# Reworking the start-up of the first feed-forward half: first RMS norm, transposed-tile copies, first tail weight split and PE fill

A Trainium2 kernel in raw Bass, reviewed for correctness before it was run.

## The reference

~~~python
import math
import jax, jax.numpy as jnp
from jax import lax
import numpy as np
D_MODEL = 1024
BATCH = 1
SEQ = 1024
DEPTH = 1
HEAD_DIM = 64
POOL_WINDOWS = (2, 4, 8, 16)
POOL_GROUP_DIM = D_MODEL // 16
POOL_DIM = len(POOL_WINDOWS) * POOL_GROUP_DIM
ATTN_GROUPS = ((128, 1), (512, 4), (2048, 16))
N_ATTN_HEADS = (D_MODEL - POOL_DIM) // HEAD_DIM
HEADS_PER_GROUP = N_ATTN_HEADS // len(ATTN_GROUPS)
ATTN_DIM = N_ATTN_HEADS * HEAD_DIM
D_MIX = POOL_DIM + ATTN_DIM
D_IN = POOL_DIM + 3 * ATTN_DIM
D_FF = 64 * int(math.ceil(8 * D_MODEL / (3 * 64)))
RMS_EPS = 1e-6
kernel_name = "hymba_pool_dilated_alibi_macaron"
def alibi_slopes():
    s = np.array([2.0 ** (-8.0 * (i + 1) / N_ATTN_HEADS) for i in range(N_ATTN_HEADS)], np.float32)
    return jnp.asarray(s)
def rmsnorm(x, g):
    xf = x.astype(jnp.float32)
    y = xf * lax.rsqrt(jnp.mean(xf * xf, axis=-1, keepdims=True) + RMS_EPS)
    return (y * g.astype(jnp.float32)).astype(x.dtype)
def swiglu(h, w_gate, w_up, w_down):
    return (jax.nn.silu(h @ w_gate) * (h @ w_up)) @ w_down
def pool_mixer(u, w_lin, scale):
    B, S, _ = u.shape
    G = len(POOL_WINDOWS)
    uf = u.astype(jnp.float32).reshape(B, S, G, POOL_GROUP_DIM)
    csum = jnp.concatenate([jnp.zeros((B, 1, G, POOL_GROUP_DIM), jnp.float32),
                            jnp.cumsum(uf, axis=1)], axis=1)
    t = jnp.arange(S)
    outs = []
    for g, w in enumerate(POOL_WINDOWS):
        lo = jnp.clip(t - w // 2, 0, S)
        hi = jnp.clip(t - w // 2 + w, 0, S)
        cg = csum[:, :, g]
        win_sum = jnp.take(cg, hi, axis=1) - jnp.take(cg, lo, axis=1)
        mean = win_sum / (hi - lo).astype(jnp.float32)[None, :, None]
        outs.append(mean - uf[:, :, g])
    y = jnp.stack(outs, axis=2).astype(u.dtype)
    y = jnp.einsum('bsgc,gce->bsge', y, w_lin)
    return y.reshape(B, S, POOL_DIM) * scale
def dilated_window_attention(q, k, v, window, dilation, slopes):
    B, S, H, Dh = q.shape
    n_side = (window // 2) // dilation
    blk = n_side
    L = S // dilation
    nb = -(-L // blk)
    Lp = nb * blk
    def to_sub(a):
        return a.reshape(B, L, dilation, H, Dh).transpose(0, 2, 1, 3, 4).reshape(B * dilation, L, H, Dh)
    def windows(a):
        a = jnp.pad(to_sub(a), ((0, 0), (blk, Lp - L + blk), (0, 0), (0, 0)))
        a = a.reshape(-1, nb + 2, blk, H, Dh)
        return jnp.concatenate([a[:, :-2], a[:, 1:-1], a[:, 2:]], axis=2)
    qs = jnp.pad(to_sub(q), ((0, 0), (0, Lp - L), (0, 0), (0, 0))).reshape(-1, nb, blk, H, Dh)
    kw, vw = windows(k), windows(v)
    rel = jnp.arange(3 * blk)[None, :] - blk - jnp.arange(blk)[:, None]
    key_idx = (jnp.arange(nb)[:, None] - 1) * blk + jnp.arange(3 * blk)[None, :]
    valid = (jnp.abs(rel) <= n_side)[None] & ((key_idx >= 0) & (key_idx < L))[:, None, :]
    dist = (jnp.abs(rel) * dilation).astype(jnp.float32)
    bias = -slopes.astype(jnp.float32)[:, None, None] * dist[None]
    s = jnp.einsum('znqhd,znkhd->znhqk', qs, kw).astype(jnp.float32) * (Dh ** -0.5)
    s = jnp.where(valid[None, :, None], s + bias[None, None], -jnp.inf)
    m = jnp.max(s, axis=-1, keepdims=True)
    p = jnp.exp(s - m)
    den = jnp.sum(p, axis=-1)
    o = jnp.einsum('znhqk,znkhd->znqhd', p, vw.astype(jnp.float32))
    den_t = jnp.swapaxes(den, 2, 3)
    o = o / den_t[..., None]
    lse = jnp.swapaxes(m[..., 0], 2, 3) + jnp.log(den_t)
    def from_sub(a):
        a = a.reshape((B, dilation, Lp) + a.shape[3:])[:, :, :L]
        a = jnp.swapaxes(a, 1, 2)
        return a.reshape((B, S) + a.shape[3:])
    return from_sub(o), from_sub(lse)
def attention_mixer(q, k, v):
    B, S = q.shape[:2]
    slopes = alibi_slopes()
    outs, lses = [], []
    for gi, (window, dilation) in enumerate(ATTN_GROUPS):
        hs = slice(gi * HEADS_PER_GROUP, (gi + 1) * HEADS_PER_GROUP)
        o, lse = dilated_window_attention(q[:, :, hs], k[:, :, hs], v[:, :, hs],
                                          window, dilation, slopes[hs])
        outs.append(o)
        lses.append(lse)
    alpha = jax.nn.softmax(jnp.stack(lses, axis=0), axis=0)
    o = jnp.concatenate([outs[g] * alpha[g][..., None] for g in range(len(ATTN_GROUPS))], axis=2)
    return o.reshape(B, S, ATTN_DIM).astype(q.dtype)
def setup_inputs(seed: int = 0) -> dict:
    key = jax.random.key(seed)
    ks = jax.random.split(key, 20)
    f32 = jnp.float32
    def nrm(k, shape, fan_in):
        return jax.random.normal(k, shape, f32) * (fan_in ** -0.5)
    def gain(k, n):
        return 1.0 + 0.02 * jax.random.normal(k, (DEPTH, n), f32)
    return {
        "x": jax.random.normal(ks[0], (BATCH, SEQ, D_MODEL), f32),
        "g_ffn1_pre": gain(ks[1], D_MODEL),
        "w1_gate": nrm(ks[2], (DEPTH, D_MODEL, D_FF), D_MODEL),
        "w1_up": nrm(ks[3], (DEPTH, D_MODEL, D_FF), D_MODEL),
        "w1_down": nrm(ks[4], (DEPTH, D_FF, D_MODEL), D_FF),
        "g_ffn1_post": gain(ks[5], D_MODEL),
        "g_mix_pre": gain(ks[6], D_MODEL),
        "w_in": nrm(ks[7], (DEPTH, D_MODEL, D_IN), D_MODEL),
        "w_pool_lin": nrm(ks[8], (DEPTH, len(POOL_WINDOWS), POOL_GROUP_DIM, POOL_GROUP_DIM), POOL_GROUP_DIM),
        "pool_scale": gain(ks[9], POOL_DIM),
        "w_out": nrm(ks[10], (DEPTH, D_MIX, D_MODEL), D_MIX),
        "g_mix_post": gain(ks[11], D_MODEL),
        "g_ffn2_pre": gain(ks[12], D_MODEL),
        "w2_gate": nrm(ks[13], (DEPTH, D_MODEL, D_FF), D_MODEL),
        "w2_up": nrm(ks[14], (DEPTH, D_MODEL, D_FF), D_MODEL),
        "w2_down": nrm(ks[15], (DEPTH, D_FF, D_MODEL), D_FF),
        "g_ffn2_post": gain(ks[16], D_MODEL),
    }
def reference(x, g_ffn1_pre, w1_gate, w1_up, w1_down, g_ffn1_post, g_mix_pre, w_in,
              w_pool_lin, pool_scale, w_out, g_mix_post, g_ffn2_pre, w2_gate, w2_up,
              w2_down, g_ffn2_post):
    B, S, _ = x.shape
    for l in range(DEPTH):
        x = x + 0.5 * rmsnorm(swiglu(rmsnorm(x, g_ffn1_pre[l]), w1_gate[l], w1_up[l], w1_down[l]),
                              g_ffn1_post[l])
        h = rmsnorm(x, g_mix_pre[l])
        z = h @ w_in[l]
        u = z[..., :POOL_DIM]
        qkv = z[..., POOL_DIM:].reshape(B, S, 3, N_ATTN_HEADS, HEAD_DIM)
        a_pool = pool_mixer(u, w_pool_lin[l], pool_scale[l])
        a_attn = attention_mixer(qkv[:, :, 0], qkv[:, :, 1], qkv[:, :, 2])
        mix = jnp.concatenate([a_pool.astype(x.dtype), a_attn.astype(x.dtype)], axis=-1) @ w_out[l]
        x = x + rmsnorm(mix, g_mix_post[l])
        x = x + 0.5 * rmsnorm(swiglu(rmsnorm(x, g_ffn2_pre[l]), w2_gate[l], w2_up[l], w2_down[l]),
                              g_ffn2_post[l])
    return x
_drawn_inputs = setup_inputs
def setup_inputs(seed=0):
    import zlib
    import numpy as np
    out = dict(_drawn_inputs(seed))
    spreads = {}
    factors = {'g_ffn1_pre': 3.802,
     'g_ffn1_post': 5.631,
     'g_mix_pre': 3.698,
     'pool_scale': 12.003,
     'g_mix_post': 11.96,
     'g_ffn2_pre': 20.5,
     'g_ffn2_post': 36.563}
    for name, (base, spread) in spreads.items():
        noise = np.random.default_rng([zlib.crc32(name.encode()), seed]).standard_normal(out[name].shape)
        drawn = base * np.exp(spread * noise) if base else spread * noise
        out[name] = __import__('jax').numpy.asarray(drawn.astype(out[name].dtype))
    for name, factor in factors.items():
        out[name] = (out[name] * factor).astype(out[name].dtype)
    return out
~~~

## The kernel before

This version passed the check below.

Parts that the change does not touch are left out, as marked.

~~~python
from contextlib import ExitStack
import numpy as np
import concourse.bass as bass
from concourse import mybir
F32 = mybir.dt.float32
F32R = mybir.dt.float32r
ALU = mybir.AluOpType
ACT = mybir.ActivationFunctionType
AX = mybir.AxisListType
P = 128
SEQ, D = 1024, 1024
HALF = SEQ // 2
HT = HALF // P
NT = SEQ // P
DT = D // P
FF = 64 * -(-8 * D // (3 * 64))
HEAD = 64
NGROUP, HPG = 3, 4
POOL_DIM = D // 4
POOL_WINDOWS = (2, 4, 8, 16)
DILATION = (1, 4, 16)
N_HEADS = NGROUP * HPG
SIDE = 64
RMS_EPS = 1e-6
QK_SCALE = HEAD ** -0.5
MASKED = 1e30
NTILES = NGROUP * NT
PAD = max(POOL_WINDOWS) // 2
SLOPES = [float(np.float32(2.0 ** (-8.0 * (i + 1) / N_HEADS))) for i in range(N_HEADS)]
STAT_EXP = 7
POOL_STEPS = 1 + 2 * (2 + 4) + 4 * len(POOL_WINDOWS)
GP, PAIRS, PROD, HALF_D = 10, 11, 7, DT // 2
UNITS = 2 * GP
TAIL0 = 2 * P * GP
TAIL = FF - TAIL0 - P
X_T, Y_T, Z_T = range(3)
FIRST_G = [(X_T, 0), (Y_T, 0), (Z_T, 0)], [(Z_T, 1), (X_T, 1), (Y_T, 1)]
FIRST_M = [(0, 0), (1, 0), (0, 4), (1, 4), (0, 3), (1, 3), (0, 2), (1, 2), (0, 1), (1, 1), (0, 5), (1, 5), (0, 6), (1, 6)]
M_ORDER = FIRST_M + [(n, k) for n in range(2, UNITS) for k in range(PROD)]
M_STEPS = len(M_ORDER)
G_STEPS, D_STEPS = M_STEPS + 6, PAIRS * PROD
M_FRONT = 4
M_AT = {nk: m + 3 if m < M_FRONT else m + 6 for m, nk in enumerate(M_ORDER)}
TAIL_AT = {(X_T, 0): 0, (Y_T, 0): 1, (Z_T, 0): 2, (Z_T, 1): 7, (X_T, 1): 8, (Y_T, 1): 9}
TAIL_BANK = {(X_T, 0): 7, (Y_T, 0): 6, (Z_T, 0): 7, (Z_T, 1): 1, (X_T, 1): 5, (Y_T, 1): 1}
FIRST_STEPS = M_AT[2, 0]
G_BANK = (0, 1, 2, 3, 0, 1, 3)
OP_A11, OP_A12, OP_S2, OP_S3, OP_S1, OP_A22, OP_S4 = range(7)
OP_A21 = OP_S2
X_OP = (OP_A11, OP_S2, OP_S3, OP_S1, OP_A12, OP_A22, OP_S4)
T_AT = {1: 1, 2: 2, 3: 0, 5: 3}
T_USER = (3, 1, 2, 5)
T_LIST = [(0, 0), (0, 1), (1, 0), (0, 2), (1, 2), (0, 3), (1, 1), (1, 3)]\
    + [(n, t) for n in range(2, UNITS) for t in (0, 2, 1, 3)]
T_NO = {nt: i + 1 for i, nt in enumerate(T_LIST)}
POST_LIST = [(0, 1), (0, 2), (0, 3), (1, 1), (1, 2), (1, 3), (0, 4), (1, 4), (0, 5), (1, 5)]\
    + [(n, e) for n in range(2, UNITS) for e in range(1, 6)]
POST_NO = {ne: i + 1 for i, ne in enumerate(POST_LIST)}
POSTS = len(POST_LIST)
TURN2_AFTER = {0: 0, 1: 1, 3: 2, 4: 3}
TURN1_BANK, TURN2_BANK = (6, 0, 2, 4), (2, 0, 2, 6)
S_LIST = [(o, i) for o in (OP_S3, OP_S1, OP_S2, OP_S4) for i in range(HT)]
S_NO = {x: i + 1 for i, x in enumerate(S_LIST)}
N_S = len(S_LIST)
B11, B12, B21, B22 = range(4)
T_DOWN = [(B22,), (B21, "+", B22), (B21, "-", B11), (B12, "-", B22), (B21,), (B11,), (B12,)]
D_BANK = (4, 0, 0, 4, 0, 4, 0)
ON_TOP = (2, 6)
SUM_AT = [sum(1 for t in T_DOWN[:q] if len(t) == 3) for q in range(PROD + 1)]
D_SUMS = SUM_AT[-1] * PAIRS
AHEAD = {4: 0, 6: 1}
U_SUMS = [(0, "+", 1), (2, "+", 1), (2, "-", 0), (0, "+", 3), (3, "-", 1)]
H_OF = (7, 8, 1, 0, 4, 5, 6)
C11, C12, C21, C22 = range(4)
ACT_EVAC = [((C11, -1.0), (C12, 1.0)), ((C21, -1.0),), (), ((C22, 1.0),), (), (), ()]
DVE_EVAC = [(), (), ((C11, "+"), (C21, "+")), ((C12, "+"),), ((C11, "+"),), ((C21, "+"), (C22, "-")), ((C22, "+"),)]
W_GROUPS = [(0, 1), (1, 2), (2, 5), (5, 8), (8, 11)]
SQ1_AT, Z_AT, NEW_AT, SQ2_AT, NORM_AT = (0, 1, 2, 3), (2, 4, 6, 9), (3, 5, 7, 10), (4, 6, 8, 11), (6, 8, 10, 13)
TURN_AT, TURN_BANK, LO_AT, EVAC_AT = (14, 15, 17, 18), (4, 6, 4, 6), (15, 16, 18, 19), (11, 12, 12, 13)
RING, ST = 6, 6
LAST_PARTS = [(slice(0, D),)] * (HT - 1) + [(slice(0, HALF), slice(HALF, D))]
RAW_SLOTS = 4
IN_UNITS = (POOL_DIM + 3 * N_HEADS * HEAD) // P
OUT_UNITS = DT
OUT_TILES = [(0, 1), (2, 3, 4), (5, 6, 7)]
# ... lines 86 to 89 left out
D_SLOT = (1, 2, 0)
LATE = 5
LATE0 = D_STEPS - LATE
LATE_AHEAD = {LATE0 - 3: (LATE0 - 1, LATE0), LATE0 - 2: (LATE0 + 1, LATE0 + 2), LATE0 - 1: (LATE0 + 3,), LATE0: (LATE0 + 4,)}
_groups = [2 + 6 * a + 2 * g + e for g in range(NGROUP) for a in range(3) for e in range(2)]
IN_COLS = [_groups + [0, 1], [0, 1] + _groups]
Q_FFN, Q_MIX = (0, 16), 8
R_FFN, R_MIX = (0, 16), 8
OUT_SQ1, OUT_NEW, OUT_SQ2 = (7, 8, 16, 17, 19), (8, 9, 17, 18, 21), (9, 10, 18, 19, 22)
OUT_NORM, OUT_TURN = (10, 11, 19, 20), (12, 14, 20, 22)
EARLY = len(OUT_SQ1)
FILL, FILL_BANK = (6, 0, 8, 3, 14), (5, 5, 5, 5, 6)
STEPS = NTILES + 3
SCHEDULE = {
    (6, "mid"): [("step", 0)],
    (7, "mid"): [("step", 1)], (8, "mid"): [("step", 2)],
    (8, "end"): [("v", b) for b in range(0, 4)],
    (9, "mid"): [("between", 0)],
    (9, "end"): [("step", 3)],
    (10, "mid"): [("step", 4)], (10, "end"): [("step", 5)],
    (11, "mid"): [("step", 6)], (11, "end"): [("step", 7)],
# ... lines 111 to 119 left out
AFTER_IN = [("nat", 0), ("v", 8), ("wh", 1), ("step", 19), ("wl", 1), ("v", 9), ("pool", 0), ("step", 20), ("v", 10), ("pool", 1),
            ("step", 21), ("xh", 0), ("v", 11), ("pool", 2), ("step", 22), ("xl", 0), ("pool", 3), ("stat", 19),
            ("step", 23), ("unit", 0), ("stat", 20), ("xh", 1), ("step", 24), ("nat", 1), ("step", 25), ("step", 26)]
SCORES_FIRST = 19
LAST_VALUES = 2
HI_AT, LO_AT_ROW = 0, 32
OUT_EARLY = OUT_UNITS - 1
POOL_LO = (5, 6, 7)
V_NO, POOL_NO = (*range(8), 11, 12, 14, 16), (13, 15, 17, 18)
STAT_NO = {8: (1, 0), 9: (1, 1), 19: (2, 0), 20: (2, 1)}
TR_NAT, TR_ROWS, TR_END = (10, 21), 22, 36
SPREAD_IN = {l: (20 + 2 * l, 21 + 2 * l) for l in range(2, OUT_UNITS)}
TR_BANK = [4 + b for b in range(4)] + [7] * 7 + [5, 7] * 5 + [5] + [7, 4, 5, 6] * 3 + [7, 4]
TR_ON_DVE = (1, 3, 4, 5, 7, 10, 11, 16, 21, *range(22, TR_END))
TR_ON_ACT = [b not in TR_ON_DVE for b in range(TR_END)]
# ... lines 135 to 152 left out
def layer_program(nc, io, out, xs1, xs2):
    hd = nc.dram_tensor("hd_dram", (PROD, PAIRS, P, HALF), F32).ap()
    ctx = ExitStack()
    with ctx:
        def sb(name, shape, dt=F32):
            return ctx.enter_context(nc.sbuf_tensor(name, shape, dt))
        def over(kb, name, shape, dt=F32):
            with ExitStack() as st:
                if kb:
                    st.enter_context(nc.sbuf_tensor("in_front_of_" + name, [P, 256 * kb], F32))
                return st.enter_context(nc.sbuf_tensor(name, shape, dt))
        def sem(name):
            return ctx.enter_context(nc.semaphore(name))
# ... lines 166 to 182 left out
        with ExitStack() as st:
            st.enter_context(nc.sbuf_tensor("in_front_of_wins", [P, 4 * D], F32))
            wins = [st.enter_context(nc.sbuf_tensor(f"win{n}", [P, PAD + SEQ], F32)) for n in (0, 1)]
# ... lines 186 to 221 left out
        with ExitStack() as st:
            st.enter_context(nc.sbuf_tensor("in_front_of_probsT", [P, 136 * 256 + 2 * (PAD + SEQ)], F32))
            probsT = st.enter_context(nc.sbuf_tensor("probsT", [P, 2, 2, HPG * P], F32))
# ... lines 225 to 232 left out
        ps = ctx.enter_context(nc.psum_tensor("ps", [P, 8, 512], F32))
# ... lines 234 to 252 left out
        ahead_done = sem("ahead_done")
        y_act = sem("y_act")
        y_dve = sem("y_dve")
        mix_act = sem("mix_act")
        mix_dve = sem("mix_dve")
        mix_fin = sem("mix_fin")
        s3_done = sem("s3_done")
        s14_done = sem("s14_done")
        xcopy_done = sem("xcopy_done")
        tail_in = [sem(f"tail_in{t}") for t in range(3)]
        tail_act = sem("tail_act")
        up_in = sem("up_in")
        tail_done = sem("tail_done")
        pad_done = sem("pad_done")
        shi_done = sem("shi_done")
        slo_done = sem("slo_done")
        ident_in = sem("ident_in")
        const_in = sem("const_in")
        w_pool_in = sem("w_pool_in")
# ... lines 272 to 434 left out
        def _(sp):
# ... lines 436 to 477 left out
            def load_operand(p, d):
                q, j = divmod(d, PAIRS)
                if d >= ST:
                    sp.wait_ge(lo_done, D0[p] + d - ST + 1)
                else:
                    sp.wait_ge(used, G0[p] + G_STEPS - (5 if d < 4 else 4))
                sp.wait_ge(h_out, 16 * PROD * (PAIRS * p + j + 1))
                sp.dma_start(st_op[:, d % ST, 0:HALF], hd[q, j, :, :]).then_inc(st_in[d % ST], 16)
            def load_down(p, b, g):
                j0, j1 = W_GROUPS[g]
                w, cols = io[f"w{p + 1}_down"], slice(b % 2 * HALF, (b % 2 + 1) * HALF)
                if j0 == 0:
                    rows = (P, TAIL)[b // 2]
                    r0 = TAIL0 + b // 2 * P
                    sp.dma_start(wd_block(b, 0)[0:rows, :], w[r0:r0 + rows, cols]).then_inc(wd_in[b][g], 16)
                    return
                dst = wd12[j0 // 5][:, j0 % 5:j0 % 5 + j1 - j0, :] if b == B12 else wd[b][:, j0:j1, :]
                rows = w[2 * P * (j0 - 1):2 * P * (j1 - 1), cols].rearrange("(j h p) c -> h p j c", h=2, p=P)
                sp.dma_start(dst, rows[b // 2]).then_inc(wd_in[b][g], 16)
            def down(p):
                end = G0[p] + G_STEPS
                for d in range(4):
                    load_operand(p, d)
                sp.wait_ge(used, end - 4)
                load_down(p, B22, 0)
                load_down(p, B22, 1)
                load_operand(p, 4)
                load_operand(p, 5)
                sp.wait_ge(used, end - 3)
                for g in (2, 3, 4):
                    load_down(p, B22, g)
                sp.wait_ge(used, end)
                for g in (0, 1):
                    load_down(p, B21, g)
# ... lines 512 to 520 left out
            def load_proj(u, dst, src):
                k = u - IN_U0[0]
                sp.wait_ge(lo_done, D0[0] if k < RAW_SLOTS else u - RAW_SLOTS + 1)
                sp.dma_start(dst(raw[:, k % RAW_SLOTS, :]), src).then_inc(p_loaded[k % RAW_SLOTS], 16)
            def project():
                for hf in (0, 1):
                    for l, col in enumerate(IN_COLS[hf]):
                        load_proj(IN_U0[hf] + l, lambda ap: ap.rearrange("p (a f) -> p a f", a=DT),
                                  io["w_in"].rearrange("(a p) f -> p a f", p=P)[:, :, col * P:(col + 1) * P])
                for n in range(3 * OUT_UNITS):
                    l = n % OUT_UNITS
                    load_proj(OUT_U0 + n, lambda ap: ap, io["w_out"][l * P:(l + 1) * P, :])
            def load_x0(i):
                sp.dma_start(y_tile(i), io["x"][i * P:(i + 1) * P, :]).then_inc(x0_in[i], 16)
            for i in range(HT):
                load_x0(i)
            for t in range(3):
                load_tail(0, t)
            for i in range(HT, NT):
                load_x0(i)
            for ap, name in ((edge[:, :, :], "edge"), (pool_scale[:, :], "pool_scale"), (distance[:, :], "distance")):
                sp.dma_start(ap, io[name]).then_inc(const_in, 16)
            gate_up(0)
            down(0)
            project()
            for t in range(3):
                load_tail(1, t)
            gate_up(1)
            down(1)
            for n, (i, c) in enumerate((i, c) for i in range(HT) for c in LAST_PARTS[i]):
                sp.wait_ge(last_dve, n + 1)
                sp.dma_start(out[HALF + i * P:HALF + (i + 1) * P, c], y1[:, i, c]).then_inc(last_out, 16)
            sp.wait_ge(last_out, 16 * (NT + 1))
        @block.scalar
        def _(act):
            def hi_tail(p, t):
                if p:
                    act.wait_ge(tr_done, TR_END)
                act.wait_ge(tail_in[t], (16, 16, 32)[t] * (p + 1))
                act.activation(tail_w[t][:, 0, :], raw[:, t, :], ACT.Copy).then_inc(hi_done, 1)
            def hi_g(p, m):
                n, k = M_ORDER[m]
                if m >= RING:
                    act.wait_ge(used, g_step(p, *M_ORDER[m - RING]))
                elif p:
                    act.wait_ge(used, G0[1])
                if k in T_AT:
                    act.wait_ge(t_done, len(T_LIST) * p + T_NO[n, T_AT[k]])
                    src = t_tile(n, T_AT[k])
                else:
                    act.wait_ge(u_loaded[unit_slot(n)], 16 * (GP * p + n // 2 + 1))
                    src = w_block(n, {0: B11, 4: B21, 6: B22}[k])
                act.activation(small(m % RING, 0), src, ACT.Copy).then_inc(hi_done, 4 if m == M_FRONT - 1 else 1)
            def hi_d(p, d):
                q, j = divmod(d, PAIRS)
                hi = d_ops(p, d)[0]
                if p and d in (LATE0, LATE0 + 1):
                    act.wait_ge(lo_done, D0[p] + PAIRS * (PROD - 1))
                elif p and d > LATE0:
                    act.wait_ge(used, D0[p] + d - LATE + 1)
                else:
                    act.wait_ge(used, G0[p] + G_STEPS - 4 + 2 * d if d < 3 else D0[p] + d - 2)
                act.wait_ge(st_in[d % ST], 16 * sum(1 for p2 in (0, 1) for d2 in range(D_STEPS)
                                                    if (p2, d2) <= (p, d) and d2 % ST == d % ST))
# ... lines 585 to 588 left out
                else:
                    plain_ready(act, p, q, j)
                    act.activation(hi[:, 0:HALF], src[:, 0:HALF], ACT.Copy)
                    a = act.activation(hi[:, HALF:D], wd_block(T_DOWN[q][0], j), ACT.Copy)
                a.then_inc(hi_done, 1)
            def hi_proj(u):
                k = u - IN_U0[0]
# ... lines 596 to 603 left out
                act.activation(big(out_slot(u), 0), raw[:, k % RAW_SLOTS, :], ACT.Copy)\
                   .then_inc(hi_done if u < OUT_U0 else w_hi_done, 1)
            squares = [0, 0]
            def x_load(r):
# ... lines 608 to 610 left out
                if r in (0, 1):
                    act.wait_ge(lo_done, D0[0])
                if r in (R_MIX, R_MIX + 1):
                    act.wait_ge(pT_done, NTILES)
                if r in (R_FFN[1], R_FFN[1] + 1):
                    act.wait_ge(lo_done, D0[1])
                if r >= NT:
                    x_stored(act, r - NT)
                src = (io["x"], xs1, xs2)[r // NT]
                act.dma_start(x_buf[:, r % 2, :], src[i * P:(i + 1) * P, :]).then_inc(x_in[r % 2], 16)
            def x_store(r):
                i = r % NT
                act.wait_ge(xnew_done, r + 1)
                dst = (xs1, xs2, out)[r // NT][i * P:(i + 1) * P, :]
                act.dma_start(dst, y_tile(i)).then_inc(x_out[r % 2] if r < R_FFN[1] else last_out, 16)
            def sq1(r, junk, ready):
                i = r % NT
                ready(i)
                wait(act, sq1_done, r)
                wait(act, sq2_done, squares[0])
                squares[1] = r + 1
                act.activation(junk, y_tile(i), ACT.Square, accum_out=ss1[:, i:i + 1]).then_inc(sq1_done, 1)
            def half0(p):
                return lambda i: half0_ready(act, p, i)
# ... lines 635 to 639 left out
            def sq2(q, junk):
                i = q % NT
                if q < NT:
                    act.wait_ge(x0_in[i], 16)
                else:
                    act.wait_ge(xnew_done, q - NT + 1)
                    act.wait_ge(sq2_done, q)
                    act.wait_ge(sq1_done, squares[1])
                squares[0] = q + 1
                act.activation(junk, y_tile(i), ACT.Square, accum_out=ss2[:, i:i + 1]).then_inc(sq2_done, 1)
            def x_hi(q, bank):
                act.wait_ge(xT_done, q + 1)
                if q in (HT, Q_FFN[1] + HT):
                    act.wait_ge(sq2_done, q - HT + NT)
                for b, dst in enumerate(x_split(q, 0)):
                    a = act.activation(dst, x_turned(bank, b), ACT.Copy)
                a.then_inc(xhi_done, 1)
            def x_copy(q, bank, late=False):
                if late:
                    act.wait_ge(xlo_done, q + 1)
                act.activation(y0[:, q % NT, :], ps[:, bank:bank + 2, :].rearrange("p a b -> p (a b)"), ACT.Copy)\
                   .then_inc(xcopy_done, 1)
            def s_hi(p, o):
                for i in range(HT):
                    if o in (OP_S2, OP_S3):
                        act.wait_ge(xlo_done, Q_FFN[p] + HT + i + 1)
                    else:
                        act.wait_ge(s14_done, 2 * (HT * p + i) + (1 if o == OP_S1 else 2))
                    if i == 0 and o != OP_S3:
                        act.wait_ge(used, G0[p] + TAIL_AT[(Z_T, 1) if o == OP_S1 else (Y_T, 1)] + 1)
                    if i == 0 and o == OP_S1:
                        act.wait_ge(tail_done, 4 * p + 2)
                    act.activation(xg[:, o, 0, :, i * P:(i + 1) * P], s_sum(o, i).rearrange("p (a c) -> p a c", a=HALF_D),
                                   ACT.Copy).then_inc(shi_done, 1)
            def silu_tail(p, t, half):
                act.wait_ge(used, G0[p] + TAIL_AT[t, half] + 1)
                src, rows = ps[:, TAIL_BANK[t, half], :], P if t == X_T else TAIL
                if half == 1:
# ... lines 678 to 680 left out
                if t == Z_T:
                    n = 3 * (2 * p + half) + (3 if half == 0 else 2)
                    if half == 0:
                        act.wait_ge(xn_done, Q_FFN[p] + NT)
                    act.activation(up_rows(half)[TAIL:P, :], src[TAIL:P, :], ACT.Copy).then_inc(tail_act, 1)
                    act.wait_ge(tail_act, n)
                    act.dma_start(up_rows(half)[0:TAIL, :], up_rows(half)[TAIL:P, :]).then_inc(up_in, 16)
            def keep_m1(p, n):
                act.wait_ge(used, g_step(p, n, 0))
                if n % 2 and n >= 2:
                    act.wait_ge(h_done, 4 * (GP * p + n // 2 - 1) + 2)
                act.activation(m1b[:, n % 2, :], ps[:, g_bank(n, 0), :], ACT.Copy).then_inc(m1_done, 1)
            def silu(p, n, b):
                j = n // 2
# ... lines 695 to 909 left out
            def out_x_hi(n):
# ... lines 911 to 915 left out
                x = mixT[:, n % OUT_UNITS, tiles[0] * P:(tiles[-1] + 1) * P]
                act.activation(hs_out[0][:, n % 3, 0:x.shape[-1]], x, ACT.Copy).then_inc(hi_done, 1)
            def out_hi(n):
                hi_proj(OUT_U0 + n)
                out_x_hi(n)
            def evac_mix(part):
                for b, i in enumerate(OUT_TILES[part]):
                    if b < len(OUT_TILES[part]) - 1:
                        act.wait_ge(mix_fin, sum(len(t) - 1 for t in OUT_TILES[:part]) + b + 1)
                    else:
                        act.wait_ge(used, OUT_U0 + OUT_UNITS * (part + 1))
                    act.activation(y_tile(i)[:, 0:HALF], ps[:, 2 * b, :], ACT.Copy).then_inc(mix_act, 1)
            def project_out():
                x_load(R_MIX)
# ... lines 930 to 957 left out
                    if i + 2 < NT:
                        x_load(R_MIX + i + 2)
                    sq2(Q_FFN[1] + i, junk_f[:, :])
            def last_tiles():
                for i in range(HT):
                    act.wait_ge(y_dve, evac_count(DVE_EVAC, 1, PROD - 1, i, 0))
                    act.wait_ge(sq1_done, R_FFN[1] + HT + i)
                    act.activation(junk_d[:, HALF:D], y_at(C22, i), ACT.Square, accum_out=ss1[:, HT + i:HT + i + 1])\
                       .then_inc(sq1_done, 1)
            act.dma_start(g_pre_r[:, :], io["g_ffn1_pre"].to_broadcast([P, D])).then_inc(g0_in, 16)
            act.dma_start(ident[:, :], io["ident"]).then_inc(ident_in, 16)
            for i in range(HT):
                sq2(i, junk_0[:, i, :])
            for i in range(HT):
                if i == 2:
                    hi_tail(0, X_T)
                x_hi(i, TURN1_BANK[i])
                if i == 0:
                    x_copy(0, TURN1_BANK[0])
            hi_tail(0, Y_T)
            x_copy(1, TURN1_BANK[1], late=True)
            sq2(4, junk_0[:, 4, :])
            x_copy(2, TURN1_BANK[2], late=True)
            sq2(5, junk_0[:, 5, :])
            x_copy(3, TURN1_BANK[3], late=True)
            sq2(6, junk_0[:, 6, :])
            sq2(7, junk_0[:, 7, :])
            hi_tail(0, Z_T)
# ... lines 986 to 997 left out
        def _(dve):
            def lo_tail(p, t):
                dve.wait_ge(hi_done, G0[p] + t + 1)
                dve.tensor_tensor(tail_w[t][:, 1, :], raw[:, t, :], tail_w[t][:, 0, :].bitcast(F32), ALU.subtract)\
                   .then_inc(lo_done, 1)
            def lo_g(p, m):
                n, k = M_ORDER[m]
                dve.wait_ge(hi_done, g_step(p, n, k))
                src = t_tile(n, T_AT[k]) if k in T_AT else w_block(n, {0: B11, 4: B21, 6: B22}[k])
                dve.tensor_tensor(small(m % RING, 1), src, small(m % RING, 0).bitcast(F32), ALU.subtract)\
                   .then_inc(lo_done, 4 if m == M_FRONT - 1 else 1)
            def lo_d(p, d):
                q, j = divmod(d, PAIRS)
                dve.wait_ge(hi_done, D0[p] + d + 1)
                src, (hi, lo) = st_op[:, d % ST, :], d_ops(p, d)
                if len(T_DOWN[q]) == 3:
                    a = dve.tensor_tensor(lo, src, hi.bitcast(F32), ALU.subtract)
                else:
                    dve.tensor_tensor(lo[:, 0:HALF], src[:, 0:HALF], hi[:, 0:HALF].bitcast(F32), ALU.subtract)
                    a = dve.tensor_tensor(lo[:, HALF:D], wd_block(T_DOWN[q][0], j), hi[:, HALF:D].bitcast(F32),
                                          ALU.subtract)
                a.then_inc(lo_done, 1)
            def w_lo(u):
                k, b = u - IN_U0[0], out_slot(u)
                return dve.tensor_tensor(big(b, 1), raw[:, k % RAW_SLOTS, :], big(b, 0).bitcast(F32), ALU.subtract)
            def lo_proj(u):
                dve.wait_ge(hi_done, u + 1)
                w_lo(u).then_inc(lo_done, 1)
            def scale_y(r, g_post):
                y = y_tile(r % NT)
# ... lines 1028 to 1424 left out
            def evac_mix(part):
                for b, i in enumerate(OUT_TILES[part]):
                    if b < len(OUT_TILES[part]) - 1:
                        dve.wait_ge(mix_fin, sum(len(t) - 1 for t in OUT_TILES[:part]) + b + 1)
                    else:
                        dve.wait_ge(used, OUT_U0 + OUT_UNITS * (part + 1))
                    dve.tensor_copy(y_tile(i)[:, HALF:D], ps[:, 2 * b + 1, :]).then_inc(mix_dve, 1)
            def project_out():
                dve.wait_ge(g_in, 64)
# ... lines 1434 to 1464 left out
            def last_tiles():
                dve.wait_ge(x_last_in, 16)
                def finish(i):
# ... lines 1468 to 1470 left out
                    for c in LAST_PARTS[i]:
                        y = y1[:, i, c]
                        dve.scalar_tensor_tensor(out=y, in0=y, scalar=r1[:, HT + i:HT + i + 1], in1=x_last[:, i, c],
                                                 op0=ALU.mult, op1=ALU.add).then_inc(last_dve, 1)
                for i in range(HT):
                    evac(1, PROD - 1, i)
                    if i:
                        finish(i - 1)
                    y, c = y_at(C22, i), slice(HT + i, HT + i + 1)
                    dve.wait_ge(sq1_done, R_FFN[1] + HT + i + 1)
                    dve.wait_ge(msa_done, i + 1)
                    dve.tensor_scalar(ms1[:, c], ss1[:, c], 4.0 / D, msa[:, i:i + 1], ALU.mult, ALU.add)\
                       .then_inc(ms1_done, 1)
                    dve.tensor_tensor(y, y, g_post_b[:, HALF:D], ALU.mult).then_inc(zb_done, 1)
                finish(HT - 1)
            dve.wait_ge(g0_in, 16)
            for i in range(HT):
                x_norm(i, g_pre_r)
            x_lo(0, TURN1_BANK[0], copied=True)
            x_lo(1, TURN1_BANK[1])
            lo_tail(0, X_T)
            x_lo(2, TURN1_BANK[2])
            x_lo(3, TURN1_BANK[3])
            lo_tail(0, Y_T)
            x_norm(4, g_pre_r)
            x_norm(5, g_pre_r)
            lo_tail(0, Z_T)
            x_norm(6, g_pre_r)
            x_norm(7, g_pre_r)
            gate_up(0)
            down(0)
            project_in(0)
# ... lines 1503 to 1511 left out
        def _(pool):
            pool.memset(neg_half[:, :], -0.5).then_inc(zeroed, 1)
            pool.wait_ge(zeroed, 1)
            def rstd(ss, ms, r, i, ms_done, n, half):
                f = 4.0 if half else 1.0
                c = slice(i, i + 1)
                pool.tensor_scalar(ms[:, c], ss[:, c], f / D, f * RMS_EPS, ALU.mult, ALU.add).then_inc(ms_done, 1)
                pool.wait_ge(ms_done, n + 1)
                return pool.tensor_tensor(r[:, c], ms[:, c], neg_half[:, :], ALU.pow)
            def scale_of_y(r):
                pool.wait_ge(sq1_done, r + 1)
                rstd(ss1, ms1, r1, r % NT, ms1_done, r, not R_MIX <= r < R_FFN[1]).then_inc(r1_done, 1)
            def scale_x(q):
                pool.wait_ge(sq2_done, q + 1)
                rstd(ss2, ms2, r2, q % NT, ms2_done, q, False).then_inc(r2_done, 1)
            def gains(post_to, post_of, pre_to=None, pre_of=None):
                if post_of:
                    pool.dma_start(post_to[:, :], io[post_of].to_broadcast([P, D])).then_inc(g_in, 16)
                if pre_of:
                    pool.dma_start(pre_to[:, :], io[pre_of].to_broadcast([P, D])).then_inc(g_in, 16)
            def t_add(p, n, t):
                if n:
                    pool.wait_ge(lo_done, g_step(p, n - 1, T_USER[t]))
                elif p:
                    pool.wait_ge(xnew_done, R_MIX + 7 + t // 2)
# ... lines 1537 to 1548 left out
            def tail_sums(p):
                for x, (a, op, b) in enumerate(U_SUMS):
# ... lines 1551 to 1555 left out
                    pool.tensor_tensor(tail_operand(4 + x), tail_operand(a), tail_operand(b),
                                       ALU.add if op == "+" else ALU.subtract).then_inc(u_done, 1)
            def h_sums(p, j):
                for x, (a, op, b) in enumerate(U_SUMS[:2] if j == GP - 1 else U_SUMS):
                    pool.wait_ge(h_done, 4 * (GP * p + j) + max(a, b) + 1)
                    pool.tensor_tensor(h_operand(4 + x), hst[:, a, :], hst[:, b, :],
                                       ALU.add if op == "+" else ALU.subtract).then_inc(u_done, 1)
            def first_steps(p):
                if p:
# ... lines 1565 to 1576 left out
                t_add(p, 1, 3)
            def gate_up(p):
                first_steps(p)
                for n in range(2, UNITS):
# ... lines 1581 to 1615 left out
            def pooling():
# ... lines 1617 to 1622 left out
                END = PAD + SEQ
# ... lines 1624 to 1646 left out
                pool.wait_ge(q_zeroed, 2)
                pool.memset(both, 0.0).then_inc(q_zeroed, 1)
            def pool_weights():
                pool.wait_ge(used, IN_U0[1])
                pool.memset(sel_w[:, :, :], 0.0).then_inc(zeroed, 1)
                pool.wait_ge(zeroed, 2)
                for n in range(len(POOL_WINDOWS)):
                    a = (n % 2) * HEAD
                    pool.dma_start(sel_w[a:a + HEAD, n // 2, a:a + HEAD], io["w_pool_lin"][n]).then_inc(w_pool_in, 16)
            for i in range(NT):
                scale_x(i)
            gate_up(0)
            down(0)
            for i in range(HT, NT):
                scale_of_y(R_FFN[0] + i)
                scale_x(Q_MIX + i)
            pool_weights()
            pool.wait_ge(const_in, 3 * 16)
            pooling()
# ... lines 1666 to 1670 left out
            for n, at in enumerate((HI_AT, LO_AT_ROW)):
                r = slice(at, at + N_HEADS)
                pool.tensor_copy(spread_w[r, :].rearrange("p (h e) -> p h e", e=HEAD),
                                 ident[r, r].rearrange("p (h o) -> p h o", o=1)
                                 .to_broadcast([N_HEADS, N_HEADS, HEAD])).then_inc(spread_in, 1)
                pool.wait_ge(spread_in, n + 1)
            pool.wait_ge(pv_done, NTILES)
# ... lines 1678 to 1699 left out
            for i in range(HT):
                c = slice(HT + i, HT + i + 1)
                pool.wait_ge(ms1_done, R_FFN[1] + HT + i + 1)
                pool.tensor_tensor(r1[:, c], ms1[:, c], neg_half[:, :], ALU.pow).then_inc(r1_done, 1)
        @block.tensor
        def _(pe):
            def turn_x(q, bank):
                pe.wait_ge(xn_done, q + 1)
                i = q % NT
                if q < Q_MIX + HT:
                    if q >= Q_MIX and i >= 2:
                        pe.wait_ge(xlo_done, q - 1)
                elif q != Q_FFN[1]:
                    pe.wait_ge(xlo_done, q)
                src = y_tile(q % NT)
                for a in range(DT):
# ... lines 1716 to 1721 left out
            def turn_second(p, i):
# ... lines 1723 to 1727 left out
                elif i == 2:
                    pe.wait_ge(xlo_done, q - 1)
                elif p == 0:
                    pe.wait_ge(xlo_done, 3 - i)
                    pe.wait_ge(xcopy_done, 3 - i)
                else:
                    pe.wait_ge(mix_act, 7 - i)
# ... lines 1735 to 1740 left out
            def tail_product(p, t, half):
                s = TAIL_AT[t, half]
                bank = TAIL_BANK[t, half]
                if s == 0:
                    pe.wait_ge(hi_done, G0[p] + 1)
                    pe.wait_ge(xhi_done, Q_FFN[p] + HT)
                elif half == 0:
                    pe.wait_ge(lo_done, G0[p] + t + 1)
                else:
                    pe.wait_ge(xlo_done, Q_FFN[p] + NT)
                if s < 2:
                    if p == 0:
                        pe.wait_ge(xcopy_done, 1)
                    else:
                        pe.wait_ge(xlo_done, Q_FFN[1] + HT)
                        pe.wait_ge(xcopy_done, 2 * HT)
                elif s == 2:
                    pe.wait_ge(tail_act, 6 * p + 1)
                elif s == 9:
                    pe.wait_ge(tail_act, 6 * p + 5)
                acc = ps[:, bank, :]
                hi, lo = (tail_w[t][:, part, :].rearrange("p (a f) -> p a f", a=DT) for part in (0, 1))
                if s == 0:
                    for a in range(DT):
                        x_hi = xg[:, (OP_A11, OP_A12)[a // HALF_D], 0, a % HALF_D, :]
                        pe.matmul(acc, hi[:, a, :], x_hi, start=(a == 0), stop=False)
                    pe.wait_ge(lo_done, G0[p] + 1)
                    for a in range(DT):
                        x_hi = xg[:, (OP_A11, OP_A12)[a // HALF_D], 0, a % HALF_D, :]
                        pe.matmul(acc, lo[:, a, :], x_hi, start=False, stop=False)
                    pe.wait_ge(xlo_done, Q_FFN[p] + HT)
                    for a in range(DT):
                        x_lo = xg[:, (OP_A11, OP_A12)[a // HALF_D], 1, a % HALF_D, :]
                        mm = pe.matmul(acc, hi[:, a, :], x_lo, start=False, stop=(a == DT - 1))
                    mm.then_inc(used, 1)
                    return
                for a in range(DT):
                    o = ((OP_A11, OP_A12), (OP_A21, OP_A22))[half][a // HALF_D]
                    x_hi, x_lo = xg[:, o, 0, a % HALF_D, :], xg[:, o, 1, a % HALF_D, :]
                    pe.matmul(acc, hi[:, a, :], x_hi, start=(a == 0), stop=False)
                    pe.matmul(acc, hi[:, a, :], x_lo, start=False, stop=False)
                    mm = pe.matmul(acc, lo[:, a, :], x_hi, start=False, stop=(a == DT - 1))
                mm.then_inc(used, 1)
            def product(p, m):
                n, k = M_ORDER[m]
                bank, slot, o = g_bank(n, k), m % RING, X_OP[k]
                pe.wait_ge(lo_done, g_step(p, n, k))
                if n == 0 and o not in (OP_A11, OP_A12, OP_A22):
                    pe.wait_ge(slo_done, N_S * p + S_NO[o, HT - 1])
                if n < 2:
                    if (n, k) == (0, 0):
                        if p == 0:
                            pe.wait_ge(xcopy_done, HT)
                        else:
                            pe.wait_ge(mix_act, NT)
# ... lines 1796 to 1821 left out
                mm.then_inc(used, 1)
            def gate_up(p):
                for t, half in FIRST_G[0]:
                    tail_product(p, t, half)
# ... lines 1826 to 2057 left out
            def spread_coefficients(l):
                for c, b in enumerate(SPREAD_IN[l]):
# ... lines 2060 to 2064 left out
                    w, cols = spread_w[:, (l - 2) * P:(l - 1) * P], slice(c * HALF, (c + 1) * HALF)
                    pe.matmul(ps[:, bank, :], w, coef_rows[:, cols], start=True, stop=True).then_inc(tr_done, 1)
            def out_unit(n, only=None):
                part, l = n // OUT_UNITS, n % OUT_UNITS
                u, tiles = OUT_U0 + n, OUT_TILES[part]
                pe.wait_ge(lo_done, u + 1)
                b = out_slot(u)
                for m in only or ((1, 0) if n == 0 else range(len(tiles))):
# ... lines 2073 to 2100 left out
                            turn_x(Q_FFN[1] + i, 6)
                    out_unit(n)
                    if 2 <= n < OUT_UNITS - 2:
                        spread_coefficients(n + 2)
            pe.wait_ge(ident_in, 16)
            for i in range(HT):
                fill(i)
                turn_x(i, TURN1_BANK[i])
            pe.wait_ge(xlo_done, 1)
            pe.wait_ge(xcopy_done, 1)
            fill(HT)
            gate_up(0)
            down(0)
            project_in()
            project_in_and_attend()
            project_out()
            gate_up(1)
            down(1)
def constants():
# ... lines 2120 to 2134 left out
def kernel(**inputs):
# ... lines 2136 to 2147 left out
    io = {n: nc.dram_tensor(f"in_{n}_dram", a.shape, F32, kind="ExternalInput").ap() for n, a in arrays.items()}
    out = nc.dram_tensor("out_dram", (SEQ, D), F32, kind="ExternalOutput").ap()
    xs1 = nc.dram_tensor("xs1_dram", (SEQ, D), F32).ap()
    xs2 = nc.dram_tensor("xs2_dram", (SEQ, D), F32).ap()
# ... lines 2152 to 2155 left out
~~~

## The change

The change shortens the path from the first input tiles to the first real product. ScalarE folds the mean into the square for tiles 0 to 3, VectorE adds epsilon, and GpSimd only takes the power. GpSimd also makes the high part of the first tail weight, the copy of transposed tile 0 is split by PSUM bank, and the first product takes its cross terms in the order in which they become ready. The gain and constant loads move, and the PE fill counts are adjusted to the new timing.

~~~diff
--- before.py
+++ after.py
@@ -21,8 +21,9 @@
 DILATION = (1, 4, 16)
 N_HEADS = NGROUP * HPG
 SIDE = 64
 RMS_EPS = 1e-6
+MEAN_SCALE = D ** -0.5
 QK_SCALE = HEAD ** -0.5
 MASKED = 1e30
 NTILES = NGROUP * NT
 PAD = max(POOL_WINDOWS) // 2
@@ -97,9 +98,9 @@
 R_FFN, R_MIX = (0, 16), 8
 OUT_SQ1, OUT_NEW, OUT_SQ2 = (7, 8, 16, 17, 19), (8, 9, 17, 18, 21), (9, 10, 18, 19, 22)
 OUT_NORM, OUT_TURN = (10, 11, 19, 20), (12, 14, 20, 22)
 EARLY = len(OUT_SQ1)
-FILL, FILL_BANK = (6, 0, 8, 3, 14), (5, 5, 5, 5, 6)
+FILL, FILL_BANK = (8, 6, 3, 3, 16), (5, 5, 5, 5, 7)
 STEPS = NTILES + 3
 SCHEDULE = {
     (6, "mid"): [("step", 0)],
     (7, "mid"): [("step", 1)], (8, "mid"): [("step", 2)],
@@ -258,8 +259,10 @@
         mix_fin = sem("mix_fin")
         s3_done = sem("s3_done")
         s14_done = sem("s14_done")
         xcopy_done = sem("xcopy_done")
+        bank7_copied = sem("bank7_copied")
+        eps_done = sem("eps_done")
         tail_in = [sem(f"tail_in{t}") for t in range(3)]
         tail_act = sem("tail_act")
         up_in = sem("up_in")
         tail_done = sem("tail_done")
@@ -531,17 +534,19 @@
                     l = n % OUT_UNITS
                     load_proj(OUT_U0 + n, lambda ap: ap, io["w_out"][l * P:(l + 1) * P, :])
             def load_x0(i):
                 sp.dma_start(y_tile(i), io["x"][i * P:(i + 1) * P, :]).then_inc(x0_in[i], 16)
-            for i in range(HT):
+            load_x0(0)
+            sp.dma_start(g_pre_r[:, :], io["g_ffn1_pre"].to_broadcast([P, D])).then_inc(g0_in, 16)
+            for i in range(1, HT):
                 load_x0(i)
             for t in range(3):
                 load_tail(0, t)
             for i in range(HT, NT):
                 load_x0(i)
+            gate_up(0)
             for ap, name in ((edge[:, :, :], "edge"), (pool_scale[:, :], "pool_scale"), (distance[:, :], "distance")):
                 sp.dma_start(ap, io[name]).then_inc(const_in, 16)
-            gate_up(0)
             down(0)
             project()
             for t in range(3):
                 load_tail(1, t)
@@ -645,9 +650,10 @@
                     act.wait_ge(xnew_done, q - NT + 1)
                     act.wait_ge(sq2_done, q)
                     act.wait_ge(sq1_done, squares[1])
                 squares[0] = q + 1
-                act.activation(junk, y_tile(i), ACT.Square, accum_out=ss2[:, i:i + 1]).then_inc(sq2_done, 1)
+                act.activation(junk, y_tile(i), ACT.Square, scale=MEAN_SCALE if q < HT else 1.0,
+                               accum_out=ss2[:, i:i + 1]).then_inc(sq2_done, 1)
             def x_hi(q, bank):
                 act.wait_ge(xT_done, q + 1)
                 if q in (HT, Q_FFN[1] + HT):
                     act.wait_ge(sq2_done, q - HT + NT)
@@ -658,8 +664,12 @@
                 if late:
                     act.wait_ge(xlo_done, q + 1)
                 act.activation(y0[:, q % NT, :], ps[:, bank:bank + 2, :].rearrange("p a b -> p (a b)"), ACT.Copy)\
                    .then_inc(xcopy_done, 1)
+            def x_copy_first(half):
+                b = TURN1_BANK[0] + half
+                act.activation(y0[:, 0, half * HALF:(half + 1) * HALF], ps[:, b, :], ACT.Copy)\
+                   .then_inc((xcopy_done, bank7_copied)[half], 1)
             def s_hi(p, o):
                 for i in range(HT):
                     if o in (OP_S2, OP_S3):
                         act.wait_ge(xlo_done, Q_FFN[p] + HT + i + 1)
@@ -963,18 +973,17 @@
                     act.wait_ge(y_dve, evac_count(DVE_EVAC, 1, PROD - 1, i, 0))
                     act.wait_ge(sq1_done, R_FFN[1] + HT + i)
                     act.activation(junk_d[:, HALF:D], y_at(C22, i), ACT.Square, accum_out=ss1[:, HT + i:HT + i + 1])\
                        .then_inc(sq1_done, 1)
-            act.dma_start(g_pre_r[:, :], io["g_ffn1_pre"].to_broadcast([P, D])).then_inc(g0_in, 16)
             act.dma_start(ident[:, :], io["ident"]).then_inc(ident_in, 16)
             for i in range(HT):
                 sq2(i, junk_0[:, i, :])
             for i in range(HT):
-                if i == 2:
-                    hi_tail(0, X_T)
                 x_hi(i, TURN1_BANK[i])
-                if i == 0:
-                    x_copy(0, TURN1_BANK[0])
+                if i == 1:
+                    x_copy_first(1)
+            x_copy_first(0)
+            act.wait_ge(hi_done, G0[0] + 1)
             hi_tail(0, Y_T)
             x_copy(1, TURN1_BANK[1], late=True)
             sq2(4, junk_0[:, 4, :])
             x_copy(2, TURN1_BANK[2], late=True)
@@ -1482,16 +1491,24 @@
                     dve.tensor_scalar(ms1[:, c], ss1[:, c], 4.0 / D, msa[:, i:i + 1], ALU.mult, ALU.add)\
                        .then_inc(ms1_done, 1)
                     dve.tensor_tensor(y, y, g_post_b[:, HALF:D], ALU.mult).then_inc(zb_done, 1)
                 finish(HT - 1)
-            dve.wait_ge(g0_in, 16)
+            def add_eps(i):
+                c = slice(i, i + 1)
+                dve.wait_ge(sq2_done, i + 1)
+                dve.tensor_scalar(ms2[:, c], ss2[:, c], RMS_EPS, None, ALU.add).then_inc(eps_done, 1)
+            for i in range(3):
+                add_eps(i)
+                if i == 0:
+                    dve.wait_ge(g0_in, 16)
+                if i == 2:
+                    dve.wait_ge(r2_done, 3)
+                    add_eps(3)
+                x_norm(i, g_pre_r)
+            x_norm(3, g_pre_r)
             for i in range(HT):
-                x_norm(i, g_pre_r)
-            x_lo(0, TURN1_BANK[0], copied=True)
-            x_lo(1, TURN1_BANK[1])
+                x_lo(i, TURN1_BANK[i])
             lo_tail(0, X_T)
-            x_lo(2, TURN1_BANK[2])
-            x_lo(3, TURN1_BANK[3])
             lo_tail(0, Y_T)
             x_norm(4, g_pre_r)
             x_norm(5, g_pre_r)
             lo_tail(0, Z_T)
@@ -1522,9 +1539,9 @@
                 pool.wait_ge(sq1_done, r + 1)
                 rstd(ss1, ms1, r1, r % NT, ms1_done, r, not R_MIX <= r < R_FFN[1]).then_inc(r1_done, 1)
             def scale_x(q):
                 pool.wait_ge(sq2_done, q + 1)
-                rstd(ss2, ms2, r2, q % NT, ms2_done, q, False).then_inc(r2_done, 1)
+                rstd(ss2, ms2, r2, q % NT, ms2_done, q - HT, False).then_inc(r2_done, 1)
             def gains(post_to, post_of, pre_to=None, pre_of=None):
                 if post_of:
                     pool.dma_start(post_to[:, :], io[post_of].to_broadcast([P, D])).then_inc(g_in, 16)
                 if pre_of:
@@ -1652,9 +1669,14 @@
                 pool.wait_ge(zeroed, 2)
                 for n in range(len(POOL_WINDOWS)):
                     a = (n % 2) * HEAD
                     pool.dma_start(sel_w[a:a + HEAD, n // 2, a:a + HEAD], io["w_pool_lin"][n]).then_inc(w_pool_in, 16)
-            for i in range(NT):
+            for i in range(HT):
+                pool.wait_ge(eps_done, i + 1)
+                pool.tensor_tensor(r2[:, i:i + 1], ms2[:, i:i + 1], neg_half[:, :], ALU.pow).then_inc(r2_done, 1)
+            pool.wait_ge(tail_in[X_T], 16)
+            pool.tensor_copy(tail_w[X_T][:, 0, :], raw[:, X_T, :]).then_inc(hi_done, 1)
+            for i in range(HT, NT):
                 scale_x(i)
             gate_up(0)
             down(0)
             for i in range(HT, NT):
@@ -1749,9 +1771,9 @@
                 else:
                     pe.wait_ge(xlo_done, Q_FFN[p] + NT)
                 if s < 2:
                     if p == 0:
-                        pe.wait_ge(xcopy_done, 1)
+                        pe.wait_ge((bank7_copied, xcopy_done)[s], 1)
                     else:
                         pe.wait_ge(xlo_done, Q_FFN[1] + HT)
                         pe.wait_ge(xcopy_done, 2 * HT)
                 elif s == 2:
@@ -1763,16 +1785,16 @@
                 if s == 0:
                     for a in range(DT):
                         x_hi = xg[:, (OP_A11, OP_A12)[a // HALF_D], 0, a % HALF_D, :]
                         pe.matmul(acc, hi[:, a, :], x_hi, start=(a == 0), stop=False)
-                    pe.wait_ge(lo_done, G0[p] + 1)
-                    for a in range(DT):
-                        x_hi = xg[:, (OP_A11, OP_A12)[a // HALF_D], 0, a % HALF_D, :]
-                        pe.matmul(acc, lo[:, a, :], x_hi, start=False, stop=False)
-                    pe.wait_ge(xlo_done, Q_FFN[p] + HT)
-                    for a in range(DT):
-                        x_lo = xg[:, (OP_A11, OP_A12)[a // HALF_D], 1, a % HALF_D, :]
-                        mm = pe.matmul(acc, hi[:, a, :], x_lo, start=False, stop=(a == DT - 1))
+                    for part in ((1, 0), (0, 1))[p]:
+                        if part == 0:
+                            pe.wait_ge(lo_done, G0[p] + 1)
+                        else:
+                            pe.wait_ge(xlo_done, Q_FFN[p] + HT)
+                        for a in range(DT):
+                            x = xg[:, (OP_A11, OP_A12)[a // HALF_D], part, a % HALF_D, :]
+                            mm = pe.matmul(acc, (lo, hi)[part][:, a, :], x, start=False, stop=(part == p and a == DT - 1))
                     mm.then_inc(used, 1)
                     return
                 for a in range(DT):
                     o = ((OP_A11, OP_A12), (OP_A21, OP_A22))[half][a // HALF_D]
@@ -2106,9 +2128,9 @@
             for i in range(HT):
                 fill(i)
                 turn_x(i, TURN1_BANK[i])
             pe.wait_ge(xlo_done, 1)
-            pe.wait_ge(xcopy_done, 1)
+            pe.wait_ge(bank7_copied, 1)
             fill(HT)
             gate_up(0)
             down(0)
             project_in()
~~~

## The check

The check is the build for the chip, then a run in the instruction-level simulator with its race detector on. The run must end, and the outputs must be finite and agree with the reference within bounds. The ways it can end:

A. it passes
B. a data race: two accesses to the same memory (SBUF, PSUM or DRAM) that nothing orders, a PSUM bank conflict among them
C. a semaphore race: a wait that different increments can meet, or an increment or clear that is not ordered with a wait and can change what the wait sees
D. deadlock or hang: instructions wait on each other for ever, whether the build finds the cycle, the simulator stops, or the run times out
E. NaN or inf turns up in an output or on the way
F. wrong values: finite, but they differ from the reference by more than the check allows
G. a read of memory that was never written or still holds another tile's data, or an access out of bounds
H. the build refuses the kernel: no space, an operand or instruction that the hardware rules do not allow, or a check of the builder such as low-precision accumulation
I. the chip stops the program with an error

## The review, before the run

**Tile 0 in banks 6 and 7 (least trusted).** Tile 0 is turned into banks 6 and 7 (`TURN1_BANK[0]` is 6).
- Readers: `x_hi(0)` and the two `x_copy_first` halves on ScalarE, `x_lo(0)` on VectorE.
- The old code paired `x_copy(0)` with `x_lo(0, ..., copied=True)`. The other tiles still use `late=True`, which waits on `xlo_done`.
- No visible wait orders `x_copy_first` against `x_lo(0)`. `bank7_copied` is awaited only by PE, and `x_copy_first(0)` has no `xlo_done` wait.
- Both sides only read PSUM, so no value can change through ordering. The Trainium skill's PSUM page does count read against read in one bank and quadrant as a collision.
- By the skill's VectorE cycle table, a 512-column PSUM read takes about 570 ns on ScalarE and 660 ns on VectorE.
- `x_copy_first(1)` follows `x_hi(1)`, while VectorE should be in `x_norm(2)` or `x_norm(3)`. `x_lo(0)` then probably starts with bank 6.
- `x_copy_first(0)` follows `x_hi(3)`, which needs the turn after `x_norm(3)`. By then `x_lo(0)` should be over.
- The accesses look apart in time, but by placement, not by a semaphore. A detector that demands order between reads of one bank would report it.

**PE writes to those banks.**
- `fill(HT)` now writes bank 7 after `xlo_done` 1 and `bank7_copied` 1, so all readers of bank 7 are finished.
- Tail step 0 (bank 7) waits on `bank7_copied`. Step 1 (bank 6) waits on `xcopy_done` 1, which `x_copy_first(0)` raises.
- `xcopy_done` still reaches 4. Bank 7 is copied earlier in ScalarE's order, so value 1 still covers all of tile 0.
- The overwrite of `y0[:, 0, :]` follows `xT_done`, hence PE's read.
- Fills 0 to 3 use bank 5 before `turn_x(3)` on the same engine.

**Norm.**
- Scale 1/32 inside the square gives sum/1024. `add_eps` adds 1e-6, and GpSimd raises to -0.5, the same formula as before.
- The scale returns to 1.0 for q ≥ 4, where `rstd` still divides by D.
- `ms2_done` loses four increments. `scale_x` passes `q - HT`, so q = 4 waits for 1. The visible calls agree.
- Chain: `sq2_done` → `eps_done` → `r2_done` → `x_norm`. Four increments meet waits 1 to 4.
- `add_eps(3)` waits on `r2_done` 3, which needs only `eps_done` 3, already issued. There is no cycle.

**First tail weight.**
- GpSimd waits on `tail_in[X_T]` 16, copies, and raises `hi_done` to 1.
- ScalarE runs `act.wait_ge(hi_done, G0[0] + 1)` before its own first increment, so the two incrementing engines are ordered.
- The visible lines support an fp32r destination on GpSimd: the low part uses `.bitcast(F32)`, and GpSimd already fills the matmul operand `spread_w`.
- GpSimd's copy follows `eps_done` 4, so any overlap with scratch for squares 0 to 3 stays ordered.

**Reordered first product.**
- For p = 0, part 1 is hi × x_lo after `xlo_done` 4. Part 0 is lo × x_hi after `lo_done` 1, with `stop` on part 0.
- For p = 1 the old order remains, with `stop` on part 1. There is one `start` only.
- VectorE now runs four `x_lo` calls before `lo_tail(0, X_T)`, matching this order.

**Progress.** `x_copy(1, late=True)` needs `xlo_done` 2, which precedes VectorE's wait for `hi_done`. No loop appears.

**Loads.** `g0_in` still receives one 16. The constants move after the SP loads of `gate_up(0)`, and the visible `const_in` wait is later, before `pooling()`. A hidden earlier waiter would hang, but nothing suggests one.

The bank 6 and 7 reads remain unproved. They only read, and their placement looks fitted to the timeline, so passing is somewhat more likely.

Chances: A 0.56, B 0.31, C 0.02, D 0.04, E 0.01, F 0.03, G 0.01, H 0.02, I 0.00.

Forecast: A.

## The result

The version failed with a data race.

~~~text
PsumBankConflict: PSUM bank conflict (core 0): DVE READ(ps) and the earlier Activation READ(ps) both use PSUM bank 7, partitions 0-31, and nothing orders them: the earlier instruction is Activation instruction #10 and engine DVE is only synchronized with Activation instructions through #7. Two engines may not access one 2048-byte PSUM bank within the same 32-partition quadrant at the same time, reads included and whether or not their bytes overlap (here partitions 0-127 on Activation and 0-127 on DVE): the bank is one single-ported RAM per partition and the hardware does not arbitrate. On trn2 the NEFF runs to completion and NRT reports TRAINIUM_NC_ERROR_TYPE_PSUM_COLLISION (NRT_EXEC_COMPLETED_WITH_ERR, code 1004), a colliding read can return corrupted data and a colliding Activation or DVE write is mostly dropped; measured for every pairing of a PE write, an Activation read or write and a DVE read or write in one block, clean across quadrants and across banks. Order the two with a semaphore wait, or put them on different banks. (neuron-cc's scheduler fences such pairs, in a pass concourse does not run; Tile serializes the accesses to each PSUM bank.)
Prior Instruction I-1149 : ACT Activation out=[dt.float32@y0_set+512:[[4096, 128], [1, 512]]] in=[dt.float32@ps_set+3584:[[4096, 128], [1, 512]], 0, 1, 0] func=ActivationFunctionType.Copy  update:S[bank7_copied]++1
Current Instruction I-4158 : DVE TensorTensor out=[dt.float32r@xg_set+6144:[[28672, 128], [512, 4], [1, 128]]] in=[dt.float32@ps_set+3584:[[4096, 128], [1, 512]], dt.float32@xg_set+4096:[[28672, 128], [512, 4], [1, 128]]] op=AluOpType.subtract  update:S[xlo_done]++1
Prior Instruction Traceback:
  File
~~~

## The repair

A later version passed the same check. Against the failing version:

~~~diff
--- before.py
+++ after.py
@@ -973,20 +973,21 @@
                     act.wait_ge(y_dve, evac_count(DVE_EVAC, 1, PROD - 1, i, 0))
                     act.wait_ge(sq1_done, R_FFN[1] + HT + i)
                     act.activation(junk_d[:, HALF:D], y_at(C22, i), ACT.Square, accum_out=ss1[:, HT + i:HT + i + 1])\
                        .then_inc(sq1_done, 1)
             act.dma_start(ident[:, :], io["ident"]).then_inc(ident_in, 16)
             for i in range(HT):
                 sq2(i, junk_0[:, i, :])
             for i in range(HT):
                 x_hi(i, TURN1_BANK[i])
-                if i == 1:
+                if i == 0:
                     x_copy_first(1)
+            act.wait_ge(xlo_done, 1)
             x_copy_first(0)
             act.wait_ge(hi_done, G0[0] + 1)
             hi_tail(0, Y_T)
             x_copy(1, TURN1_BANK[1], late=True)
             sq2(4, junk_0[:, 4, :])
             x_copy(2, TURN1_BANK[2], late=True)
             sq2(5, junk_0[:, 5, :])
             x_copy(3, TURN1_BANK[3], late=True)
             sq2(6, junk_0[:, 6, :])
@@ -1499,18 +1500,19 @@
             for i in range(3):
                 add_eps(i)
                 if i == 0:
                     dve.wait_ge(g0_in, 16)
                 if i == 2:
                     dve.wait_ge(r2_done, 3)
                     add_eps(3)
                 x_norm(i, g_pre_r)
             x_norm(3, g_pre_r)
+            dve.wait_ge(bank7_copied, 1)
             for i in range(HT):
                 x_lo(i, TURN1_BANK[i])
             lo_tail(0, X_T)
             lo_tail(0, Y_T)
             x_norm(4, g_pre_r)
             x_norm(5, g_pre_r)
             lo_tail(0, Z_T)
             x_norm(6, g_pre_r)
             x_norm(7, g_pre_r)
~~~

## Which parts matter

Each of these was run through the same check:

- only the part of the repair at lines 982 to 984 (from `if i == 1:`) of the failing version: failed with a data race, as before
- only the part of the repair at lines 1508 to 1508 (from `for i in range(HT):`) of the failing version: failed with a data race ("PsumBankConflict: PSUM bank conflict (core 0): Activation READ(ps) and the earlier DVE READ(ps) both use PSUM bank 6, partitions 0-31, and nothing orders them: the earlier instruction is DVE instruction #9 and engine Activation is only synchronized with DVE instructions through #8. Two engines may not access one 2048-byte PSUM bank within the same 32-partition quadrant at the same time, reads included and whether or not their bytes overlap (here partitions 0-127 on DVE and 0-127 on Activation): the bank is one single-ported RAM per partition and the hard")

## Why

**The fault.** Turned tile 0 lies in banks 6 and 7 (`TURN1_BANK = (6, 0, 2, 4)`). After the transpose, ScalarE reads both banks twice, in `x_hi(0)` and in the two `x_copy_first` calls. VectorE reads them in `x_lo(0)`. The two engines must not read one bank and quadrant unordered.

Before the change, VectorE ran `x_lo(0, TURN1_BANK[0], copied=True)`. The body of `x_lo` is left out, but the argument and the copy right after `x_hi(0)` suggest that it waited for that copy. The change drops the argument. It also splits the copy into halves that raise `xcopy_done` and `bank7_copied`. Of these, only PE is seen to wait for `bank7_copied` (`fill(HT)` and step 0 of `tail_product`), and nothing makes VectorE wait for it.

**How the message comes about.** The prior instruction reads `ps_set+3584`, which is 7 × 512, so bank 7, and updates `bank7_copied`. That is `x_copy_first(1)`. The current one is a subtract from the same bank that updates `xlo_done`, so it is the second half of an `x_lo`.

The numbers fit this count of ScalarE's stream, if the DMA counts as an instruction and each `x_hi` issues two:

- the `ident` DMA is #1 and the four squares are #2 to #5;
- `x_hi(0)` is #6 and #7, and `x_hi(1)` is #8 and #9;
- `x_copy_first(1)` is #10.

VectorE is synchronized through #7, the end of `x_hi(0)`, which is what `x_lo(0)` needs for its `hi` operand. The copy comes three instructions later and is not covered.

**A second race.** Bank 6 has the same gap the other way round. `x_copy_first(0)` has no wait on `xlo_done`. The run with only the VectorE wait added shows it: ScalarE's read conflicts with DVE instruction #9, and ScalarE is synchronized only through #8. Four `add_eps` and four `x_norm`, taken as one instruction each, make eight, so #9 is the first half of `x_lo(0)`.

**The repair.**

- `dve.wait_ge(bank7_copied, 1)` before the `x_lo` loop puts the bank 7 copy before VectorE's reads.
- `act.wait_ge(xlo_done, 1)` before `x_copy_first(0)` puts the bank 6 copy after them. The bank 7 subtract of `x_lo(0)` raises `xlo_done`, and the bank 6 half stands before it on VectorE.

The partial runs show that neither hunk of this repair passes alone. The first hunk alone, which moves the bank 7 copy to `i == 0` and adds the ScalarE wait, fails as before. The second alone leaves the bank 6 conflict. These are real completion waits, so they cure the race.

The move from `i == 1` to `i == 0` was not run by itself. It does not order that copy with `x_lo(0)`. It lets VectorE's new wait be met earlier, since the copy no longer stands behind `x_hi(1)`. By the visible waits, the two waits with the copy left at `i == 1` should also be ordered and free of a cycle; not run.

The new fill counts, the epsilon on VectorE, the GpSimd copy of the tail weight, the reordered first product and the moved DMAs are untouched by the repair. They stand in the passing version.

**Not settled.** The bodies of `x_lo`, `x_norm` and `x_split` are left out, so the old `copied` wait and the instruction counts are inferred.

## On a chip

Yes, if the two reads overlap in time: the Trainium skill's PSUM page measured a ScalarE read against a VectorE read of one bank and quadrant raising `PSUM_COLLISION`, with status 1004 and mostly wrong data in the colliding readers. Here that could corrupt the copy of tile 0 in `y0` or its low part in `xg`. Whether the reads do overlap on a chip in this kernel is not shown by any run.

## The review in hindsight

The review named the cause and chose another letter. It wrote "No visible wait orders `x_copy_first` against `x_lo(0)`", noticed that `copied=True` was gone, and recalled that read against read counts as a collision. It even wrote "A detector that demands order between reads of one bank would report it". It then closed with "They only read, and their placement looks fitted to the timeline, so passing is somewhat more likely", and gave B only 0.31.

Two steps went wrong. "Both sides only read PSUM, so no value can change through ordering" carries over a rule for ordinary memory. In PSUM, colliding reads themselves return wrong data. And the forecast let the expected placement in time outweigh the missing wait, while a race check asks whether a semaphore forbids the overlap.

The code showed the answer before any run. Every other copy in this start-up, `x_copy(1)` to `x_copy(3)`, carries `late=True` and waits on `xlo_done`. The old tile 0 pair had its own `copied=True`. A kernel that orders each such pair of reads treats the order as required, and the change removed it for one pair without a replacement.

The remaining checks, on the norm, the counts, the GpSimd copy and progress, agree with the repaired version passing.

## What to carry to other kernels

When a change splits or moves an evacuation from PSUM, list every TensorE, ScalarE and VectorE access to each bank, reads included, and find a semaphore path between each cross-engine pair in one quadrant. Estimated times are no order. Where one signal is split into one per bank, follow each new semaphore to every engine that relied on the old one: here the repair gave each bank its own wait, and adding only VectorE's wait moved the reported conflict from bank 7 to bank 6.
